# A change to a kernel

A Trainium2 kernel in raw Bass. Each change is traced through the code before it is run; then its result is given, and at the end why.

## The inputs

From the reference program:

~~~python
D_MODEL = 1024
BATCH = 1
SEQ = 128
DEPTH = 4
DEC_BATCH = 1
DEC_SEQ = 256
PAST_LEN = 128
GRID_W = 64
N_MIXERS = 4
N_LAYERS_POOL = (DEPTH + 3) // 4
N_LAYERS_SSD = (DEPTH + 2) // 4
N_LAYERS_CONV = (DEPTH + 1) // 4
N_LAYERS_ATTN = DEPTH // 4
N_MOD = 6
EPS = 1e-6
POOL_WINDOWS = (2, 4, 8, 16)
POOL_GROUP = D_MODEL // len(POOL_WINDOWS)
SSD_D_INNER = 2 * D_MODEL
SSD_HEAD_DIM = 64
SSD_HEADS = SSD_D_INNER // SSD_HEAD_DIM
SSD_GROUPS = 8
SSD_STATE = 128
SSD_CONV = 3
SSD_CHUNK = 128
SSD_GN = SSD_GROUPS * SSD_STATE
SSD_CONV_DIM = SSD_D_INNER + 2 * SSD_GN
SSD_IN_DIM = SSD_D_INNER + SSD_CONV_DIM + 2 * SSD_HEADS
CONF_KERNEL = 31
ATTN_HEADS = 8
ATTN_KV_HEADS = 2
ATTN_HEAD_DIM = 128
ROPE_THETA = 10000.0
Q_BLOCK = 128
FFN_DIM = 2816
FFN_CONV = 3
kernel_name = 'hybrid_diffusion_prefix_trunk_step'
~~~

The reference program's inputs, by name, type and shape:

~~~text
x_prompt: float32 [1, 128, 1024]
x_sample: float32 [1, 256, 1024]
state_ssd: float32 [1, 1, 2, 32, 64, 128]
cache_k: float32 [1, 1, 128, 2, 128]
cache_v: float32 [1, 1, 128, 2, 128]
c: float32 [1, 1024]
c_ctx: float32 [1024]
w_mod: float32 [4, 1024, 6144]
b_mod: float32 [4, 6144]
norm_g: float32 [4, 4, 1024]
pool_w: float32 [1, 4, 256, 256]
pool_scale: float32 [1, 1024]
ssd_w_in: float32 [1, 1024, 6208]
ssd_conv_w: float32 [1, 3, 4096]
ssd_conv_b: float32 [1, 4096]
ssd_dt_bias: float32 [1, 2, 32]
ssd_a_log: float32 [1, 2, 32]
ssd_d: float32 [1, 2, 32]
ssd_norm_g: float32 [1, 2048]
ssd_w_out: float32 [1, 2048, 1024]
conf_w_in: float32 [1, 1024, 2048]
conf_b_in: float32 [1, 2048]
conf_dw: float32 [1, 31, 1024]
conf_dw_b: float32 [1, 1024]
conf_ln_g: float32 [1, 1024]
conf_ln_b: float32 [1, 1024]
conf_w_out: float32 [1, 1024, 1024]
conf_b_out: float32 [1, 1024]
attn_w_qkv: float32 [1, 1024, 1536]
attn_q_g: float32 [1, 128]
attn_k_g: float32 [1, 128]
attn_w_o: float32 [1, 1024, 1024]
ffn_w_in: float32 [4, 1024, 5632]
ffn_dw: float32 [4, 3, 5632]
ffn_dw_b: float32 [4, 5632]
ffn_w_out: float32 [4, 2816, 1024]
~~~

## The kernel

This version passes the check below. Parts that the changes do not touch are left out, as marked.

~~~python
from contextlib import ExitStack
import numpy as np
import concourse.bass as bass
from concourse import mybir
F32 = mybir.dt.float32
F32R = mybir.dt.float32r
BF16 = mybir.dt.bfloat16
ALU = mybir.AluOpType
ACT = mybir.ActivationFunctionType
AX = mybir.AxisListType
P = 128
D = 1024
KD = D // P
CTX, LAT = 128, 256
LAT0 = CTX + 1
COLS = CTX + 1 + LAT + 1
AT = [0, LAT0, LAT0 + P]
# ... lines 18 to 20 left out
DEPTH = 4
# ... lines 22 to 27 left out
INNER = 2048
SSD_HEADS, HEAD = 32, 64
GROUPS, STATE = 8, 128
HPG = SSD_HEADS // GROUPS
GW = HPG * HEAD
KI = INNER // P
CONV_TILES = KI + 2 * GROUPS
# ... lines 35 to 40 stand in the diff
CGAP = REACH + CTX + REACH + 1 + LAT + REACH
# ... lines 42 to 49 left out
C_DWB, C_LNG, C_LNB, C_ALL = (C_BIN + k * KD for k in (2, 3, 4, 5))
AH, AKV, AD = 8, 2, 128
REP = AH // AKV
PAST = 128
# ... lines 54 to 58 left out
A_COS, A_SIN, A_PERM, A_G, A_V, A_ALL = 0, LAT, 2 * LAT, 2 * LAT + AD, 2 * LAT + AD + 2, 2 * LAT + AD + 2 + AKV * AD
SLOTS = 4
WIDE = 1024
# ... lines 62 to 74 left out
class Linear:
    def __init__(self, name, chunks, width=WIDE):
        self.name, self.chunks, self.width = name, chunks, width
def plan():
# ... lines 79 to 85 stand in the diff
        if l == 3:
            order += [Linear("qk", QK), Linear("v", 2), Linear("attn_out", KD)]
        order += [Linear(f"ffn_in{l}", FFN_TILES), Linear(f"ffn_out{l}", KF)]
# ... lines 89 to 91 left out
        s.n0, s.conv0 = n, conv
# ... lines 93 to 100 left out
def mod_plan():
    total = 6 * DEPTH
    phases = [list(range(START_VECTORS))]
    while phases[-1][-1] + 1 < total:
        first = phases[-1][-1] + 1
        phases.append(list(range(first, min(first + END_VECTORS, total))))
    slot, uses, before, last, count = [], [], [], {}, {}
# ... lines 108 to 116 left out
def build_trunk(nc, a, out):
    lin, order, owner, dve_at = plan()
    phases, mod_slot, mod_uses, mod_before = mod_plan()
    chunks = len(owner)
    with ExitStack() as ctx:
        def sb(name, shape, dt=F32, stack=ctx):
            return stack.enter_context(nc.sbuf_tensor(name, shape, dt))
        def sem(name):
            return ctx.enter_context(nc.semaphore(name))
        x = sb("x", [P, 3, D])
        h_hi = sb("h_hi", [P, KD, COLS], F32R)
        h_lo = sb("h_lo", [P, KD, COLS], F32R)
# ... lines 129 to 131 left out
        w_hi = sb("w_hi", [P, SLOTS, WIDE], F32R)
        w_lo = sb("w_lo", [P, SLOTS, WIDE], F32R)
        mod_raw = sb("mod_raw", [P, 2, 2 * D])
        gb = sb("gb", [P, 2, D])
        rowc = sb("rowc", [P, D])
        junk = sb("junk", [P, D], BF16)
        ident = sb("ident", [P, P])
        ones = sb("ones", [P, P])
        tri = sb("tri", [P, 2, P])
# ... lines 141 to 183 left out
        with ExitStack() as part:
            zt = sb("zt", [P, KI, COLS], F32, part)
            xbc = sb("xbc", [P, CONV_TILES, COLS], F32, part)
            state0 = sb("state0", [P, 2, 2, GW], F32, part)
# ... lines 188 to 194 stand in the diff
            y_lo = sb("y_lo", [P, KI, COLS], F32R, part)
# ... lines 196 to 206 left out
        with ExitStack() as part:
# ... lines 208 to 218 left out
            row_max = sb("row_max", [P, 2], F32, part)
# ... lines 220 to 225 stand in the diff
        flat_gb = gb[:, :, :].rearrange("p s n -> p (s n)")
        flat_wk = wk[:, :, :].rearrange("p s n -> p (s n)")
# ... lines 228 to 236 stand in the diff
        to_end = flat_stage[:, 512:704].rearrange("p (c h) -> p c h", c=3)
        full_decay = flat_stage[:, 704:896].rearrange("p (c h) -> p c h", c=3)
        state1 = by_dir(flat_stage[:, 896:1408])
        cb_mask = by_dir(flat_stage[:, 1408:1664])
        dt_columns = flat_stage[0:NDT, 1408:1408 + COLS]
# ... lines 242 to 246 left out
        pair = [ctx.enter_context(nc.psum_tensor(f"pair{i}", [P, 1024], F32)) for i in range(4)]
        def bank(i):
            return pair[i // 2][:, i % 2 * 512:(i % 2 + 1) * 512]
# ... lines 250 to 255 left out
        def tile_bank(j):
            return bank((j + 2) % 4)
# ... lines 258 to 267 left out
        w_used = sem("w_used")
        mod_loaded = [sem(f"mod_loaded{i}") for i in range(MOD_SLOTS)]
        mod_used = sem("mod_used")
# ... lines 271 to 284 left out
        weighed = sem("weighed")
# ... lines 286 to 292 left out
        h_lo_dve = sem("h_lo_dve")
# ... lines 294 to 299 left out
        conv_done = sem("conv_done")
# ... lines 301 to 304 left out
        evac = sem("evac")
# ... lines 306 to 308 left out
        dt_pe = sem("dt_pe")
        dt_act = sem("dt_act")
# ... lines 311 to 320 stand in the diff
        s_xend = sem("s_xend")
        s_cs = sem("s_cs")
        s_state = sem("s_state")
        s_taken = sem("s_taken")
        s_y = sem("s_y")
# ... lines 326 to 331 stand in the diff
        y_hi_ready = sem("y_hi_ready")
# ... lines 333 to 379 left out
        att_lo = sem("att_lo")
# ... lines 381 to 387 stand in the diff
            return s.width if s.name.startswith("conf") else s.width // 2
        def event(t, c):
            return 3 * t + c
# ... lines 391 to 395 left out
        def wait_out(engine, t, c):
            if c < 2:
                engine.wait_ge(out_done, 2 * t + c + 1)
            else:
                engine.wait_ge(w_used, lin[OUT[t]].n0 + lin[OUT[t]].chunks)
        def steps():
            for g in range(GROUPS):
# ... lines 403 to 408 stand in the diff
            return [(0, 1), (0,), (1,)][c]
# ... lines 410 to 415 left out
        def end_pieces(t):
            return range(first_piece(t + 1), first_piece(t + 1) + MOD_PIECES * len(phases[t + 1])) if t < 7 else range(0)
# ... lines 418 to 435 left out
            def did(self, ins):
                ins.then_inc(self.sem, 1)
                self.n += 1
                return self.n
            def wait(self, n=None):
                self.engine.wait_ge(self.sem, self.n if n is None else n)
        @block.sync
        def _(sp):
# ... lines 444 to 450 left out
            def load_to(n):
                while done[0] < n:
                    m = done[0]
                    s = owner[m]
                    if m >= SLOTS:
                        sp.wait_ge(w_low_pool, m - SLOTS + 1)
                        sp.wait_ge(w_low_dve, dve_at[m - SLOTS])
                    sp.dma_start(raw[:, m % SLOTS, 0:s.width], a[s.name][m - s.n0]).then_inc(w_loaded[m % SLOTS], 16)
                    done[0] += 1
# ... lines 460 to 495 left out
            sp.wait_ge(rows_ready, 3)
# ... lines 497 to 515 stand in the diff
                sp.wait_ge(s_out, 3 * GROUPS)
            def g_read(i):
                return (MOD_BYTES * (i + 1) - 1) // (8 * COLS)
            for n, s in enumerate(order[1:], 1):
# ... lines 520 to 526 left out
                elif s.name.startswith("ffn_out"):
                    l = int(s.name[-1])
                    t = 2 * l + 1
                    for k in range(s.chunks):
                        load_to(s.n0 + k + 1)
                        if t < 7:
# ... lines 533 to 535 left out
                            for i in range(6):
                                if k == min(g_read(i) + 7, KF - 1):
                                    sp.wait_ge(w_used, s.n0 + g_read(i) + 1)
                                    load_ends(t, 2 + i)
# ... lines 540 to 557 stand in the diff
                    load_ends(2, *range(MOD_SLOTS, 12))
                elif s.name == "conf_in":
# ... lines 560 to 595 left out
        def _(pool):
            done = [0]
            def low_to(n):
                while done[0] < min(n, chunks):
                    m = done[0]
                    w = low_split(owner[m])
                    pool.wait_ge(w_rounded, m + 1)
                    pool.tensor_tensor(w_lo[:, m % SLOTS, 0:w], raw[:, m % SLOTS, 0:w],
                                       w_hi[:, m % SLOTS, 0:w].bitcast(F32), ALU.subtract).then_inc(w_low_pool, 1)
                    done[0] += 1
# ... lines 606 to 626 left out
            for d in range(2):
                sign = -1 if d else 1
# ... lines 629 to 635 stand in the diff
                        pool.wait_ge(s_state, u)
                    for d in state_dirs(c):
                        h0 = d * SSD_HEADS + g * HPG
                        ins = pool.tensor_tensor(x_end[:, d, :].rearrange("p (h q) -> p h q", h=HPG), xt,
# ... lines 640 to 642 left out
                    if u >= SCAN_SLOTS:
                        pool.wait_ge(s_y, u - SCAN_SLOTS + 1)
                    for d in range(2):
                        h0 = d * SSD_HEADS + g * HPG
                        pool.tensor_tensor(x_dt[u % SCAN_SLOTS][:, d, :].rearrange("p (h q) -> p h q", h=HPG), xt,
# ... lines 648 to 655 stand in the diff
                                [P, HPG, P]), ALU.mult).then_inc(s_cs, 1)
# ... lines 657 to 664 stand in the diff
                        pool.tensor_tensor(ssd_sum, ssd_sq[:, 0, :], ssd_sq[:, 1, :], ALU.add).then_inc(y_sq_added, 1)
                    elif m:
                        pool.wait_ge(y_sq_added, m - 1)
                        pool.tensor_tensor(ssd_sum, ssd_sum, ssd_sq[:, m % 4, :], ALU.add).then_inc(y_sq_added, 1)
# ... lines 669 to 695 left out
            def rope_pool():
                n0 = lin["qk"].n0
                pool.wait_ge(attn_loaded, 32)
                for i, t in enumerate(QK_ORDER):
                    low_to(n0 + i + 5)
                    pool.wait_ge(qk_normed, i + 1)
                    to = q_turned[:, t, :] if t < AH else k_all[:, t - AH, PAST:]
                    pool.tensor_tensor(to, qkv[:, t, LAT0:LAT0 + LAT], attn_tab[:, A_COS:A_COS + LAT],
                                       ALU.mult).then_inc(qk_cos, 1)
            low_to(lin["pool"].n0 + 2)
# ... lines 706 to 717 stand in the diff
                    low_to(lin["conf_out"].n0 + KD)
# ... lines 719 to 727 left out
        def _(act):
            done = [0]
            def round_to(n):
                while done[0] < min(n, chunks):
                    m = done[0]
                    w = owner[m].width
                    act.wait_ge(w_loaded[m % SLOTS], 16 * (m // SLOTS + 1))
                    if m >= SLOTS:
                        act.wait_ge(w_used, m - SLOTS + 1)
                    act.activation(w_hi[:, m % SLOTS, 0:w], raw[:, m % SLOTS, 0:w], ACT.Copy).then_inc(w_rounded, 1)
                    done[0] += 1
# ... lines 739 to 806 left out
            def ffn_in(l):
                s = lin[f"ffn_in{l}"]
                p0 = l * PAIRS
                for j in range(FFN_TILES):
# ... lines 811 to 815 left out
                    act.activation(acc[:, j % 4, :], tile_bank(j)[:, 0:COLS], ACT.Identity, scale=taps[:, l, j, 1:2],
                                   bias=taps[:, l, j, 3:4]).then_inc(acc_ready, 1)
# ... lines 818 to 825 left out
            def ssd_conv():
                s = lin["ssd_conv"]
                for j in range(CONV_TILES):
                    act.wait_ge(w_used, s.n0 + j + 1)
                    act.activation(xbc[:, j, :], tile_bank(j)[:, 0:COLS], ACT.Identity, scale=ssd_taps[:, j, 1:2],
                                   bias=ssd_taps[:, j, 3:4]).then_inc(acc_ready, 1)
# ... lines 832 to 834 left out
                    if j:
                        act.wait_ge(conv_done, s.conv0 + j)
# ... lines 837 to 858 stand in the diff
                        act.wait_ge(s_state, u - 1)
# ... lines 860 to 897 stand in the diff
            def conf_mix():
                s = lin["conf_in"]
                act.wait_ge(conf_loaded, 16)
                act.activation(tap_hi[:, :], conf_tab[:, CONV_DVE * TAPS31:KD * TAPS31], ACT.Copy).then_inc(tap_hi_ready, 1)
# ... lines 902 to 1022 left out
            for k in range(KD):
                act.wait_ge(pooled, k + 1)
                act.activation(h_hi[:, k, :], bank(6 + k % 2)[:, 0:COLS], ACT.Copy).then_inc(pooled_hi, 1)
            transition(0, lin["ffn_in0"].n0)
# ... lines 1027 to 1038 stand in the diff
                    round_to(lin["conf_out"].n0 + KD)
# ... lines 1040 to 1062 left out
        def _(vec):
# ... lines 1064 to 1066 left out
            def low_to(n):
                while done[0] < min(n, chunks):
                    m = done[0]
                    s = owner[m]
                    w0, w1 = low_split(s), s.width
                    if w0 < w1:
                        vec.wait_ge(w_rounded, m + 1)
                        vec.tensor_tensor(w_lo[:, m % SLOTS, w0:w1], raw[:, m % SLOTS, w0:w1],
                                          w_hi[:, m % SLOTS, w0:w1].bitcast(F32), ALU.subtract).then_inc(w_low_dve, 1)
                    done[0] += 1
# ... lines 1077 to 1204 left out
            def ssd_conv():
                s = lin["ssd_conv"]
                for j in range(CONV_TILES):
# ... lines 1208 to 1210 left out
                    vec.scalar_tensor_tensor(out=xbc[:, j, 1:COLS], in0=b[:, 0:COLS - 1], scalar=ssd_taps[:, j, 0:1],
                                             in1=xbc[:, j, 1:COLS], op0=ALU.mult, op1=ALU.add).then_inc(tap_first, 1)
                    vec.wait_ge(tap_first, c + 1)
# ... lines 1214 to 1220 stand in the diff
                    n[0] += 1
                    ins.then_inc(z_dt, 1)
                    vec.wait_ge(z_dt, n[0])
                r, v, mag, e, q = (rowc[:, j * 192:(j + 1) * 192] for j in range(5))
                v3 = v.rearrange("p (c h) -> p c h", c=3)
                vec.wait_ge(dt_pe, 1)
                link(vec.tensor_tensor(v3, bank(6)[:, 0:192].rearrange("p (c h) -> p c h", c=3),
                                       dt_rows[:, 0, :].unsqueeze(1).broadcast_to([P, 3, NDT]), ALU.add))
                link(vec.tensor_scalar(mag, v, -1.0, None, ALU.mult))
                link(vec.tensor_tensor(mag, mag, v, ALU.max))
                vec.wait_ge(dt_act, 2)
                link(vec.tensor_scalar(r, e, 2.0, None, ALU.add))
                link(vec.reciprocal(r, r))
                link(vec.tensor_tensor(r, r, e, ALU.mult))
                link(vec.tensor_tensor(mag, r, r, ALU.mult))
                link(vec.tensor_scalar(q, mag, 1.0 / 15, None, ALU.mult))
                for k in (13, 11, 9, 7, 5, 3):
                    link(vec.scalar_tensor_tensor(out=q, in0=q, scalar=1.0 / k, in1=mag, op0=ALU.add, op1=ALU.mult))
                link(vec.scalar_tensor_tensor(out=q, in0=q, scalar=1.0, in1=r, op0=ALU.add, op1=ALU.mult))
                link(vec.tensor_scalar(v, v, 0.0, None, ALU.max))
                flat_dt = dtv[:, :, :].rearrange("p c h -> p (c h)")
                link(vec.scalar_tensor_tensor(out=flat_dt, in0=q, scalar=2.0, in1=v, op0=ALU.mult, op1=ALU.add))
# ... lines 1243 to 1254 stand in the diff
                link(vec.tensor_tensor(to_end, to_end, dtv[:, :, :], ALU.mult))
                assert n[0] == DT_DVE
            def scan_dve():
# ... lines 1258 to 1260 left out
                def output(g, c, u):
                    vec.wait_ge(s_y, u + 1)
                    c0 = AT[c]
                    for t in range(2):
                        k = 2 * g + t
                        ins = vec.scalar_tensor_tensor(
# ... lines 1267 to 1272 left out
                def take_state(g, c, u):
# ... lines 1274 to 1285 left out
                    n = ch.did(vec.tensor_tensor(
                        state1[:, d, :].rearrange("p (h q) -> p h q", h=HPG),
                        state0[:, g % 2, d, :].rearrange("p (h q) -> p h q", h=HPG),
                        full_decay[:, c, h0:h0 + HPG].unsqueeze(2).broadcast_to([P, HPG, HEAD]), ALU.mult))
# ... lines 1290 to 1295 stand in the diff
                    vec.wait_ge(s_copied, u + 1)
                    if u:
# ... lines 1298 to 1325 stand in the diff
            def ssd_end():
                n0 = lin["ssd_out"].n0
                vec.wait_ge(s_out, 3 * GROUPS)
                vec.wait_ge(s_y, 3 * GROUPS)
                def y_low(m):
                    vec.wait_ge(y_hi_ready, m + 1)
                    vec.scalar_tensor_tensor(out=y_lo[:, m, :], in0=xbc[:, m, :], scalar=ssd_cols[:, 2, m:m + 1],
# ... lines 1333 to 1343 stand in the diff
            def conf_mix():
# ... lines 1345 to 1368 left out
                for m in range(KD + 2):
                    if m < KD:
                        vec.tensor_tensor(convolved[:, m, :], convolved[:, m, :], ln_inv, ALU.mult).then_inc(ln_scaled, 1)
                    if m >= 2:
                        t = m - 2
                        vec.wait_ge(mid_hi, t + 1)
                        for c0, w, k in STREAMS:
                            ins = vec.tensor_tensor(h_lo[:, t, c0:c0 + w],
# ... lines 1377 to 1469 left out
            for l in range(DEPTH):
                if l == 1:
# ... lines 1472 to 1480 stand in the diff
                    low_to(lin["conf_out"].n0 + KD)
# ... lines 1482 to 1496 left out
        def _(ten):
            def chunk_ready(n):
                ten.wait_ge(w_low_pool, n + 1)
                ten.wait_ge(w_low_dve, dve_at[n])
            def mod_piece(p):
# ... lines 1502 to 1507 left out
                for k in range(2):
                    for q in range(4):
                        ins = ten.matmul(to[32 * q:32 * q + 32, :], cond32[:, 2 * j + k, :], w[:, k, :, q, :],
                                         start=j == 0 and k == 0, stop=j == MOD_PIECES - 1 and k == 1,
                                         skip_group_check=True)
# ... lines 1513 to 1521 left out
            def turn_unit(t, c):
# ... lines 1523 to 1527 left out
                for k in range(KD):
# ... lines 1529 to 1540 stand in the diff
                ten.wait_ge(h_lo_dve, event(t, c) + 1)
            def fill(t, first, last):
                ten.wait_ge(weighed, event(t, 0) + 1)
# ... lines 1544 to 1557 left out
            def out_part(hi, lo, k, n, c, first, last):
                cols = slice(AT[c], AT[c] + P)
# ... lines 1560 to 1602 left out
            def ffn_out(l):
                s = lin[f"ffn_in{l}"]
                def free(c):
                    if c < 2:
                        ten.wait_ge(conv_done, s.conv0 + FFN_TILES - 2 * c)
# ... lines 1608 to 1626 stand in the diff
                        ten.wait_ge(s_out, u - 1)
                    ten.wait_ge(s_w, 2 * u + 2)
                    ten.wait_ge(s_xdt, 2 * u + 2)
                    if c:
                        ten.wait_ge(s_cs, 2 * v + 2)
                        ten.wait_ge(s_taken, 3 * g + 3)
                        ten.wait_ge(state_loaded[g % 2], 16 * (g // 2 + 1))
                    b = bank(4 + u % 2)
# ... lines 1635 to 1641 stand in the diff
                                terms.append((st, c_scaled[v % 2][:, d, ws]))
                        for n, (lhs, rhs) in enumerate(terms):
                            ins = ten.matmul(o, lhs, rhs, start=n == 0, stop=n == len(terms) - 1)
                    ins.then_inc(s_y, 1)
# ... lines 1646 to 1656 left out
                for g, c, u, v in steps():
# ... lines 1658 to 1661 left out
                    cols = slice(c0, c0 + P)
                    ten.transpose(b[:, 0:P], xbc[:, KI + g, cols], ident[:, :])
                    for t in range(2):
# ... lines 1665 to 1703 stand in the diff
                def ready(k):
                    ten.wait_ge(y_lo_ready, k + 1)
                    if k == KI - TAIL:
                        ten.wait_ge(y_sq_added, KI - 1)
                        for c in range(3):
                            ins = ten.matmul(bank(6)[:, c:c + 1], ssd_sum[:, AT[c]:AT[c] + P], ones[:, 0:1], start=True,
                                             stop=True, skip_group_check=True)
                        ins.then_inc(y_sum, 1)
# ... lines 1712 to 1718 stand in the diff
                in_start(3)
# ... lines 1720 to 1723 left out
                for t in range(CONV_PE):
# ... lines 1725 to 1728 left out
                    for k in range(TAPS31):
                        ten.wait_ge(diag_ready, t * TAPS31 + k + 1)
                        first, last = k == 0, k == TAPS31 - 1
# ... lines 1732 to 1992 left out
    state = np.ascontiguousarray(np.asarray(r["out_state"]).transpose(1, 2, 0)).reshape(1, 1, 2, SSD_HEADS, HEAD, STATE)
# ... lines 1994 to 1996 left out
~~~

## The check

Each version is built for the chip and then run in the instruction-level simulator with its race detector on. The run must end, and the outputs must be finite and agree with the reference within bounds. A version can fail by a data race, a semaphore race, a deadlock, NaN or inf, wrong values, a read of memory that it has not written, or a refusal by the build. The simulator fills memory that was never written with NaN and refuses most reads of bytes that still belong to an earlier tile. The race detector takes semaphore waits and drains, with what follows from them, as order. Queue order serves between TensorE's matmuls and transposes, except in the row-tile case below; on another engine it does not order a compute instruction's write after an earlier compute instruction's read, whatever the distance. It also counts as data races, when nothing orders them, two engines on one PSUM bank and 32-partition quadrant, reads included; two matmuls from different row tiles of one tiling mode into one bank and quadrant; and two Pool instructions in which different Q7 cores both read or both write the same 16 partitions, the cores being counted from each operand's start partition. A wait on an engine's compute instruction covers its earlier compute instructions. Most reads of SBUF or PSUM bytes last written under another tensor's name are refused, padding included.

## Change 1, to the kernel above

~~~diff
--- before.py
+++ after.py
@@ -35,6 +35,9 @@
 NDT = 2 * SSD_HEADS
 SCAN_LAG = 2
 SCAN_SLOTS = SCAN_LAG + 1
+SEG_SLOTS = 4
+Z_FIRST = 6
+Z_STEPS = 22
 DT_DVE = 20
 TAPS31 = 31
 REACH = TAPS31 // 2
@@ -79,7 +82,7 @@
     order = [Linear("pool", 2)]
     for l in range(DEPTH):
         if l == 1:
-            order += [Linear("ssd_conv", CONV_TILES), Linear("ssd_z", KI), Linear("ssd_dt", 1, KD * NDT),
+            order += [Linear("ssd_conv", CONV_TILES), Linear("ssd_dt", 1, KD * NDT), Linear("ssd_z", KI),
                       Linear("ssd_out", KI)]
         if l == 2:
             order += [Linear("conf_in", 2 * KD), Linear("conf_out", KD)]
@@ -188,7 +191,6 @@
             dtv = sb("dtv", [P, 3, NDT], F32, part)
             adt = sb("adt", [P, 3, NDT], F32, part)
             neg_cum = sb("neg_cum", [P, 3, NDT], F32, part)
-            back_cum = sb("back_cum", [P, 3, SSD_HEADS], F32, part)
         with ExitStack() as part:
             y_hi = sb("y_hi", [P, KI, COLS], F32R, part)
             sb("y_between", [P, KI, COLS], F32, part)
@@ -220,6 +222,7 @@
             neg_max = sb("neg_max", [P, 2], F32, part)
             row_sum = sb("row_sum", [P, 2], F32, part)
             inv_sum = sb("inv_sum", [P, 2], F32, part)
+        cum_dram = nc.dram_tensor("cum_dram", [2, 3, 2, GROUPS, HPG, P], F32, kind="Internal").ap()
         rows_dram = nc.dram_tensor("rows_dram", [2 + 2 * DEPTH, 16 * P], F32, kind="Internal").ap()
         g_hi, g_lo = g[:, :, 0, :], g[:, :, 1, :]
         flat_mod = mod_raw[:, :, :].rearrange("p s n -> p (s n)")
@@ -228,9 +231,10 @@
         flat_stage = stage[:, :, :, :].rearrange("p s k n -> p (s k n)")
         def by_dir(ap):
             return ap.rearrange("p (d n) -> p d n", d=2)
-        decay = [by_dir(flat_mod[:, k * 1024:(k + 1) * 1024]) for k in range(SCAN_SLOTS)]
-        c_scaled = [by_dir(flat_mod[:, 3072:4096]), by_dir(flat_gb[:, 1024:2048])]
-        turned = flat_gb[:, 0:1024].rearrange("p (u n) -> p u n", u=2)
+        decay = [by_dir(flat_mod[:, k * 1024:(k + 1) * 1024]) for k in range(SEG_SLOTS)]
+        c_scaled = [by_dir(flat_gb[:, k * 1024:(k + 1) * 1024]) for k in range(2)]
+        turned = rowc[:, :].rearrange("p (u n) -> p u n", u=2)
+        cum_rows = flat_wk[0:NDT, 0:2 * 3 * P].rearrange("p (k c n) -> p k c n", k=2, c=3)
         x_dt = [by_dir(flat_wk[:, k * 512:(k + 1) * 512]) for k in range(SCAN_SLOTS)]
         x_end = by_dir(flat_wk[:, 1536:2048])
         state_new = by_dir(flat_stage[:, 0:512])
@@ -311,10 +315,12 @@
         xbc_ready = sem("xbc_ready")
         s_turned = sem("s_turned")
         s_copied = sem("s_copied")
-        s_cum = sem("s_cum")
-        s_cexp = sem("s_cexp")
         s_seg = sem("s_seg")
-        s_seg_back = sem("s_seg_back")
+        s_least = sem("s_least")
+        cum_ready = sem("cum_ready")
+        cum_stored = sem("cum_stored")
+        seg_loaded = [sem(f"seg_loaded{i}") for i in range(SEG_SLOTS)]
+        rise_loaded = [sem(f"rise_loaded{i}") for i in range(2)]
         s_exp = sem("s_exp")
         s_w = sem("s_w")
         s_xdt = sem("s_xdt")
@@ -326,6 +332,7 @@
         s_out = sem("s_out")
         state_loaded = [sem(f"state_loaded{i}") for i in range(2)]
         state_stored = sem("state_stored")
+        z_silu = sem("z_silu")
         yz_ready = sem("yz_ready")
         y_sq_ready = sem("y_sq_ready")
         y_sq_added = sem("y_sq_added")
@@ -381,7 +388,7 @@
         block = ctx.enter_context(nc.Block())
         CONSTS = 6
         LOADS0 = 16 * 9
-        EVAC_Z, EVAC_DT = 0, KI
+        EVAC_DT, EVAC_Z = 0, 1
         EVAC_CONF = KI + 1
         EVAC_QK = EVAC_CONF + 2 * KD
         def low_split(s):
@@ -403,6 +410,10 @@
                 for c in range(3):
                     yield g, c, 3 * g + c, 2 * g + c - 1
         ALL_STEPS = list(steps())
+        def z_made(u):
+            return divmod(Z_FIRST * KD + min((KI - Z_FIRST) * KD, (KI - Z_FIRST) * KD * (u + 1) // Z_STEPS), KD)
+        def z_bank(m):
+            return bank((2, 3, 7)[m % 3])
         def latent_step(v):
             return 3 * (v // 2) + 1 + v % 2
         def state_dirs(c):
@@ -497,19 +508,32 @@
             load_ends(0, *range(START_SLOTS, MOD_SLOTS))
             load_to(lin["ffn_in0"].n0 + SLOTS)
             load_ends(0, *range(MOD_SLOTS, 12))
+            def heads_rows(kind, c, g):
+                return cum_dram[kind, c, :, g, :, :].rearrange("d h n -> d (h n)").unsqueeze(0).broadcast_to([P, 2, HPG * P])
             def scan_traffic():
-                for g in range(GROUPS):
-                    if g >= 2:
-                        sp.wait_ge(s_y, 3 * (g - 2) + 3)
-                        sp.wait_ge(s_taken, 3 * (g - 2) + 3)
+                z0 = lin["ssd_z"].n0
+                load_to(z0 + SLOTS + Z_FIRST)
+                sp.wait_ge(weighed, event(1, 2) + 1)
+                sp.wait_ge(mod_used, end_pieces(1)[-1] + 1)
+                sp.wait_ge(cum_stored, 32)
+                for g, c, u, v in steps():
+                    if u >= SEG_SLOTS:
+                        sp.wait_ge(s_y, u - SEG_SLOTS + 1)
+                    sp.dma_start(decay[u % SEG_SLOTS], heads_rows(0, c, g)).then_inc(seg_loaded[u % SEG_SLOTS], 16)
+                    if c:
+                        if v >= 2:
+                            sp.wait_ge(s_y, latent_step(v - 2) + 1)
+                        sp.dma_start(c_scaled[v % 2], heads_rows(1, c, g)).then_inc(rise_loaded[v % 2], 16)
                     else:
-                        sp.wait_ge(h_lo_dve, event(1, 2) + 1)
-                        sp.wait_ge(mod_used, end_pieces(1)[-1] + 1)
-                    sp.dma_start(state0[:, g % 2, :, :], a["state_in"][:, :, g * GW:(g + 1) * GW]
-                                 ).then_inc(state_loaded[g % 2], 16)
-                    if g >= 1:
-                        sp.wait_ge(s_taken, 3 * (g - 1) + 1)
-                        sp.dma_start(out["state"][:, :, (g - 1) * GW:g * GW], state_new).then_inc(state_stored, 16)
+                        if g >= 2:
+                            sp.wait_ge(s_y, 3 * (g - 2) + 3)
+                            sp.wait_ge(s_taken, 3 * (g - 2) + 3)
+                        sp.dma_start(state0[:, g % 2, :, :], a["state_in"][:, :, g * GW:(g + 1) * GW]
+                                     ).then_inc(state_loaded[g % 2], 16)
+                        if g:
+                            sp.wait_ge(s_taken, 3 * (g - 1) + 1)
+                            sp.dma_start(out["state"][:, :, (g - 1) * GW:g * GW], state_new).then_inc(state_stored, 16)
+                    load_to(z0 + z_made(u)[0] + SLOTS)
                 sp.wait_ge(s_taken, 3 * (GROUPS - 1) + 1)
                 sp.dma_start(out["state"][:, :, (GROUPS - 1) * GW:], state_new).then_inc(state_stored, 16)
                 sp.wait_ge(state_stored, 16 * GROUPS)
@@ -540,18 +564,18 @@
                     if t < 7:
                         load_to(order[n + 1].n0 + SLOTS)
                         load_ends(t, *range(MOD_SLOTS, 12))
+                elif s.name == "ssd_z":
+                    scan_traffic()
                 elif s.name == "ssd_out":
                     load_to(s.n0 + SLOTS)
-                    scan_traffic()
                     load_gate(2)
                     load_ends(2, 0, 1)
                     load_to(s.n0 + 13)
                     sp.wait_ge(w_used, s.n0 + 6)
                     load_ends(2, 2, 7)
-                    load_to(s.n0 + 15)
+                    load_to(s.n0 + s.chunks)
                     sp.wait_ge(y_lo_ready, KI)
                     load_ends(2, 4, 5, 6)
-                    load_to(s.n0 + s.chunks)
                     sp.wait_ge(w_used, s.n0 + 11)
                     load_ends(2, 3, 8)
                     load_to(order[n + 1].n0 + SLOTS)
@@ -629,7 +653,10 @@
                 pool.affine_select(out=tri[:, d, :], in_=tri[:, d, :], compare_op=ALU.is_ge, fill=0.0, base=0,
                                    pattern=[[sign, P]], channel_multiplier=-sign).then_inc(consts, 1)
             def scan_pool():
+                z0 = lin["ssd_z"].n0
+                pool.wait_ge(cum_stored, 32)
                 for g, c, u, v in steps():
+                    low_to(z0 + z_made(u - 1)[0] + SLOTS)
                     pool.wait_ge(s_copied, u + 1)
                     xt = turned[:, u % 2, P:P + GW].rearrange("p (h q) -> p h q", h=HPG)
                     if u:
@@ -648,8 +675,8 @@
                                            dtv[:, c, h0:h0 + HPG].unsqueeze(2).broadcast_to([P, HPG, HEAD]),
                                            ALU.mult).then_inc(s_xdt, 1)
                     if c:
+                        pool.wait_ge(rise_loaded[v % 2], 16 * (v // 2 + 1))
                         for d in range(2):
-                            pool.wait_ge(s_cexp, 2 * v + d + 1)
                             cs = c_scaled[v % 2][:, d, :].rearrange("p (h i) -> p h i", h=HPG)
                             c0 = AT[c]
                             pool.tensor_tensor(cs, cs, xbc[:, KI + GROUPS + g, c0:c0 + P].unsqueeze(1).broadcast_to(
@@ -657,8 +684,7 @@
             def ssd_end():
                 n0 = lin["ssd_out"].n0
                 for m in range(KI):
-                    if m + 3 < KI:
-                        low_to(n0 + m + 3)
+                    low_to(n0 + min(m + 3, KI))
                     pool.wait_ge(y_sq_ready, m + 1)
                     if m == 1:
                         pool.wait_ge(state_stored, 16 * GROUPS)
@@ -706,12 +732,10 @@
             transition(0, lin["ffn_in0"].n0)
             for l in range(DEPTH):
                 if l == 1:
-                    low_to(lin["ssd_dt"].n0 + 1)
+                    low_to(lin["ssd_z"].n0 + Z_FIRST)
                     pool.wait_ge(z_dt, DT_DVE)
                     scan_pool()
-                    low_to(lin["ssd_out"].n0 + 3)
                     ssd_end()
-                    low_to(lin["ssd_out"].n0 + KI)
                     transition(2, lin["ffn_in1"].n0)
                 if l == 2:
                     conf_pool()
@@ -837,22 +861,45 @@
                         act.activation(xbc[:, j - 1, :], xbc[:, j - 1, :], ACT.Silu).then_inc(xbc_ready, 1)
                 act.wait_ge(conv_done, s.conv0 + CONV_TILES)
                 act.activation(xbc[:, CONV_TILES - 1, :], xbc[:, CONV_TILES - 1, :], ACT.Silu).then_inc(xbc_ready, 1)
-            def ssd_z_dt():
+            def z_evac(m):
                 s = lin["ssd_z"]
-                for m in range(KI):
-                    act.wait_ge(w_used, s.n0 + m + 1)
-                    act.activation(zt[:, m, :], tile_bank(m)[:, 0:COLS], ACT.Silu).then_inc(evac, 1)
-                    round_to(s.n0 + m + 5)
+                act.wait_ge(w_used, s.n0 + m + 1)
+                act.activation(zt[:, m, :], z_bank(m)[:, 0:COLS], ACT.Copy).then_inc(evac, 1)
+                round_to(s.n0 + m + 5)
+            def dt_prepare():
                 act.wait_ge(w_used, lin["ssd_dt"].n0 + 1)
-                act.activation(dt_columns, tile_bank(KI)[0:NDT, 0:COLS], ACT.Copy).then_inc(evac, 1)
-            def dt_prepare():
+                act.activation(dt_columns, bank(7)[0:NDT, 0:COLS], ACT.Copy).then_inc(evac, 1)
+                round_to(lin["ssd_dt"].n0 + 5)
                 act.activation(rowc[:, 960:1024], dt_rows[:, 1, :], ACT.Exp).then_inc(dt_act, 1)
+                z_evac(0)
                 act.wait_ge(z_dt, 3)
                 act.activation(rowc[:, 576:768], rowc[:, 384:576], ACT.Exp, scale=-1.0).then_inc(dt_act, 1)
+                for m in range(1, 4):
+                    z_evac(m)
+                act.wait_ge(dt_pe, 2)
+                rows = bank(4)[0:NDT, 0:3 * P].rearrange("p (c n) -> p c n", c=3)
+                act.activation(cum_rows[:, 0, :, :], rows, ACT.Copy).then_inc(cum_ready, 1)
+                act.activation(cum_rows[:, 1, :, :], rows, ACT.Exp).then_inc(cum_ready, 1)
+                for k in range(2):
+                    act.wait_ge(cum_ready, k + 1)
+                    act.dma_start(cum_dram[k, :, :, :, :, :].rearrange("c d g h n -> (d g h) c n"),
+                                  cum_rows[:, k, :, :]).then_inc(cum_stored, 16)
                 act.wait_ge(z_dt, DT_DVE - 1)
                 act.activation(to_end, to_end, ACT.Exp).then_inc(dt_act, 1)
                 act.activation(full_decay, full_decay, ACT.Exp).then_inc(dt_act, 1)
+                for m in range(4, Z_FIRST):
+                    z_evac(m)
             def scan_act():
+                evacuated = Z_FIRST
+                def segments(g, c, u):
+                    act.wait_ge(seg_loaded[u % SEG_SLOTS], 16 * (u // SEG_SLOTS + 1))
+                    for d in range(2):
+                        for h in range(HPG):
+                            w = decay[u % SEG_SLOTS][:, d, h * P:(h + 1) * P]
+                            col = d * SSD_HEADS + g * HPG + h
+                            ins = act.activation(w, w, ACT.Identity, bias=neg_cum[:, c, col:col + 1])
+                    ins.then_inc(s_seg, 1)
+                segments(0, 0, 0)
                 for g, c, u, v in steps():
                     act.wait_ge(s_turned, u + 1)
                     if u >= 2:
@@ -860,38 +907,27 @@
                         act.wait_ge(s_xdt, 2 * (u - 1))
                         act.wait_ge(s_w, 2 * (u - 2) + 2)
                     act.activation(turned[:, u % 2, :], bank(u % 2), ACT.Copy).then_inc(s_copied, 1)
-                    if c:
-                        if v >= 2:
-                            act.wait_ge(s_y, latent_step(v - 2) + 1)
-                        for d in range(2):
-                            act.wait_ge(s_cum, 2 * u + d + 1)
-                            act.activation(c_scaled[v % 2][:, d, :], bank(2 + d), ACT.Exp).then_inc(s_cexp, 1)
-                    if u >= SCAN_SLOTS:
-                        act.wait_ge(s_y, u - SCAN_SLOTS + 1)
-                    act.wait_ge(s_cum, 2 * u + 2)
-                    for h in range(HPG):
-                        hs = slice(h * P, (h + 1) * P)
-                        ins = act.activation(decay[u % SCAN_SLOTS][:, 1, hs], bank(3)[:, hs], ACT.Relu, scale=-1.0,
-                                             bias=back_cum[:, c, g * HPG + h:g * HPG + h + 1])
-                    ins.then_inc(s_seg_back, 1)
-                    for d in range(2):
-                        if d:
-                            act.wait_ge(s_seg_back, u + 1)
-                        else:
-                            act.wait_ge(s_seg, u + 1)
-                        w = decay[u % SCAN_SLOTS][:, d, :]
-                        act.activation(w, w, ACT.Exp, scale=-1.0 if d else 1.0).then_inc(s_exp, 1)
+                    act.wait_ge(s_least, u + 1)
+                    w = decay[u % SEG_SLOTS][:, 0, :]
+                    act.activation(w, w, ACT.Exp).then_inc(s_exp, 1)
+                    if u + 1 < len(ALL_STEPS):
+                        segments(*ALL_STEPS[u + 1][:3])
+                    while evacuated < z_made(u)[0]:
+                        z_evac(evacuated)
+                        evacuated += 1
             def ssd_end():
                 n0 = lin["ssd_out"].n0
+                act.activation(zt[:, 0, :], zt[:, 0, :], ACT.Silu).then_inc(z_silu, 1)
                 for m in range(KI):
+                    if m + 1 < KI:
+                        act.activation(zt[:, m + 1, :], zt[:, m + 1, :], ACT.Silu).then_inc(z_silu, 1)
                     act.wait_ge(yz_ready, m + 1)
                     if m >= 4:
                         act.wait_ge(y_sq_added, m - 4 if m > 4 else 1)
                     act.activation(ssd_sq[:, m % 4, :], xbc[:, m, :], ACT.Square).then_inc(y_sq_ready, 1)
                     act.activation(y_hi[:, m, :], xbc[:, m, :], ACT.Identity, scale=ssd_cols[:, 2, m:m + 1]
                                    ).then_inc(y_hi_ready, 1)
-                    if m + 3 < KI:
-                        round_to(n0 + m + 3)
+                    round_to(n0 + min(m + 3, KI))
                 act.wait_ge(y_sum, 1)
                 act.activation(ssd_std[:, :], bank(6)[:, 0:3], ACT.Sqrt, scale=1.0 / INNER,
                                bias=eps_col[:, 0:1]).then_inc(ssd_std_ready, 1)
@@ -1027,12 +1063,9 @@
             for l in range(DEPTH):
                 if l == 1:
                     ssd_conv()
-                    ssd_z_dt()
                     dt_prepare()
                     scan_act()
-                    round_to(lin["ssd_out"].n0 + 3)
                     ssd_end()
-                    round_to(lin["ssd_out"].n0 + KI)
                     transition(2, lin["ffn_in1"].n0)
                 if l == 2:
                     conf_mix()
@@ -1214,7 +1247,7 @@
                     vec.scalar_tensor_tensor(out=xbc[:, j, 0:COLS - 1], in0=b[:, 1:COLS], scalar=ssd_taps[:, j, 2:3],
                                              in1=xbc[:, j, 0:COLS - 1], op0=ALU.mult, op1=ALU.add).then_inc(conv_done, 1)
                     low_to(s.n0 + j + 5)
-                low_to(lin["ssd_dt"].n0 + 1)
+                low_to(lin["ssd_z"].n0 + 4)
             def dt_prepare():
                 n = [0]
                 def link(ins):
@@ -1243,12 +1276,12 @@
                 link(vec.scalar_tensor_tensor(out=adt[:, :, :], in0=rowc[:, 960:1024].unsqueeze(1).broadcast_to([P, 3, NDT]),
                                               scalar=-1.0, in1=dtv[:, :, :], op0=ALU.mult, op1=ALU.mult))
                 assert n[0] == DT_DVE - 2
+                low_to(lin["ssd_z"].n0 + Z_FIRST)
                 vec.wait_ge(dt_pe, 2)
-                cum = bank(7)[:, 0:192].rearrange("p (c h) -> p c h", c=3)
-                total = bank(7)[:, 192:384].rearrange("p (c h) -> p c h", c=3)
+                cum = bank(5)[:, 0:192].rearrange("p (c h) -> p c h", c=3)
+                total = bank(5)[:, 192:384].rearrange("p (c h) -> p c h", c=3)
                 ch.did(vec.tensor_scalar(neg_cum[:, :, :], cum, -1.0, None, ALU.mult))
                 ch.did(vec.tensor_copy(full_decay, total))
-                ch.did(vec.tensor_copy(back_cum[:, :, :], cum[:, :, SSD_HEADS:]))
                 ch.wait()
                 link(vec.tensor_tensor(to_end, full_decay, neg_cum[:, :, :], ALU.add))
                 vec.wait_ge(dt_act, 4)
@@ -1290,6 +1323,12 @@
                     ch.wait(n)
                     vec.tensor_tensor(state1[:, d, :], state1[:, d, :], bank(6)[:, d * GW:(d + 1) * GW],
                                       ALU.add).then_inc(s_taken, 1)
+                def least(u):
+                    vec.wait_ge(s_seg, u + 1)
+                    w = decay[u % SEG_SLOTS]
+                    vec.tensor_tensor(w[:, 0, :], w[:, 0, :], w[:, 1, :], ALU.min).then_inc(s_least, 1)
+                z0 = lin["ssd_z"].n0
+                least(0)
                 for g, c, u, v in steps():
                     if u:
                         take_state(*ALL_STEPS[u - 1][:3])
@@ -1298,28 +1337,19 @@
                         vec.wait_ge(s_w, 2 * u)
                     for d in range(2):
                         ch.did(vec.tensor_tensor(cb_mask[:, d, :], turned[:, u % 2, P + GW:], tri[:, d, :], ALU.mult))
-                    masks = ch.n
-                    if u >= SCAN_SLOTS:
-                        vec.wait_ge(s_y, u - SCAN_SLOTS + 1)
-                    vec.wait_ge(s_cum, 2 * u + 1)
-                    if c:
-                        vec.wait_ge(s_cexp, 2 * v + 1)
-                    for h in range(HPG):
-                        col = g * HPG + h
-                        ins = vec.tensor_scalar(decay[u % SCAN_SLOTS][:, 0, h * P:(h + 1) * P], bank(2)[:, h * P:(h + 1) * P],
-                                                neg_cum[:, c, col:col + 1], 0.0, ALU.add, ALU.min)
-                        if h == HPG - 1:
-                            ins.then_inc(s_seg, 1)
-                        else:
-                            ch.did(ins)
-                    ch.wait(masks)
-                    for d in range(2):
-                        vec.wait_ge(s_exp, 2 * u + d + 1)
-                        w = decay[u % SCAN_SLOTS][:, d, :].rearrange("p (h i) -> p h i", h=HPG)
-                        vec.tensor_tensor(w, w, cb_mask[:, d, :].unsqueeze(1).broadcast_to([P, HPG, P]),
-                                          ALU.mult).then_inc(s_w, 1)
+                    ch.wait()
+                    vec.wait_ge(s_exp, u + 1)
+                    w = decay[u % SEG_SLOTS].rearrange("p d (h i) -> p d h i", h=HPG)
+                    for d in (1, 0):
+                        if d == 0:
+                            vec.wait_ge(s_w, 2 * u + 1)
+                        vec.tensor_tensor(w[:, d, :, :], w[:, 0, :, :], cb_mask[:, d, :].unsqueeze(1).broadcast_to(
+                            [P, HPG, P]), ALU.mult).then_inc(s_w, 1)
+                    if u + 1 < len(ALL_STEPS):
+                        least(u + 1)
                     if u >= SCAN_LAG:
                         output(*ALL_STEPS[u - SCAN_LAG][:3])
+                    low_to(z0 + z_made(u)[0] + SLOTS)
                 take_state(*ALL_STEPS[-1][:3])
                 for step in ALL_STEPS[-SCAN_LAG:]:
                     output(*step[:3])
@@ -1333,11 +1363,11 @@
                                              in1=y_hi[:, m, :].bitcast(F32), op0=ALU.mult, op1=ALU.subtract
                                              ).then_inc(y_lo_ready, 1)
                 for m in range(KI):
+                    vec.wait_ge(z_silu, m + 1)
                     vec.tensor_tensor(xbc[:, m, :], xbc[:, m, :], zt[:, m, :], ALU.mult).then_inc(yz_ready, 1)
                     if m:
                         y_low(m - 1)
-                    if m + 3 < KI:
-                        low_to(n0 + m + 3)
+                    low_to(n0 + min(m + 3, KI))
                 y_low(KI - 1)
                 vec.wait_ge(ssd_std_ready, 1)
                 vec.reciprocal(ssd_inv[:, :], ssd_std[:, :]).then_inc(ssd_inv_ready, 1)
@@ -1472,9 +1502,7 @@
                     ssd_conv()
                     dt_prepare()
                     scan_dve()
-                    low_to(lin["ssd_out"].n0 + 3)
                     ssd_end()
-                    low_to(lin["ssd_out"].n0 + KI)
                     transition(2, lin["ffn_in1"].n0)
                 if l == 2:
                     conf_mix()
@@ -1529,12 +1557,14 @@
                     ins = ten.transpose(pair[3][:, k * P:(k + 1) * P], wk[:, e % 2, k * P:(k + 1) * P], ident[:, :])
                     if k % 4 == 3:
                         ins.then_inc(unit_turned, 1)
+            def tile_part(to, n, w, cols, k):
+                wh, wl = (v[:, n % SLOTS, k * w:(k + 1) * w] for v in (w_hi, w_lo))
+                ten.matmul(to, wh, h_hi[:, k, cols], start=k == 0, stop=False, skip_group_check=True)
+                ten.matmul(to, wh, h_lo[:, k, cols], start=False, stop=False, skip_group_check=True)
+                return ten.matmul(to, wl, h_hi[:, k, cols], start=False, stop=k == KD - 1, skip_group_check=True)
             def tile(to, n, w, cols):
                 for k in range(KD):
-                    wh, wl = (v[:, n % SLOTS, k * w:(k + 1) * w] for v in (w_hi, w_lo))
-                    ten.matmul(to, wh, h_hi[:, k, cols], start=k == 0, stop=False, skip_group_check=True)
-                    ten.matmul(to, wh, h_lo[:, k, cols], start=False, stop=False, skip_group_check=True)
-                    ins = ten.matmul(to, wl, h_hi[:, k, cols], start=False, stop=k == KD - 1, skip_group_check=True)
+                    ins = tile_part(to, n, w, cols, k)
                 return ins
             def unit_there(t, c):
                 ten.wait_ge(h_lo_pool, event(t, c) + 1)
@@ -1608,19 +1638,43 @@
                 def ready(k):
                     ten.wait_ge(g_lo_ready, l * PAIRS + k + 1)
                 out_product(lin[f"ffn_out{l}"], 2 * l + 1, g_hi, g_lo, ready, free)
+            def z_part(m, k):
+                z = lin["ssd_z"]
+                if k == 0:
+                    if m < 2:
+                        ten.wait_ge(conv_done, lin["ssd_conv"].conv0 + CONV_TILES - 3 + m)
+                    else:
+                        ten.wait_ge(evac, EVAC_Z + m - 2 if m > 2 else EVAC_DT + 1)
+                    chunk_ready(z.n0 + m)
+                ins = tile_part(z_bank(m)[:, 0:COLS], z.n0 + m, P, slice(0, COLS), k)
+                if k == KD - 1:
+                    ins.then_inc(w_used, 1)
+            def z_tiles(first, last):
+                for m in range(first, last):
+                    for k in range(KD):
+                        z_part(m, k)
             def dt_prepare():
+                dt = lin["ssd_dt"]
+                chunk_ready(dt.n0)
+                tile(bank(7)[0:NDT, 0:COLS], dt.n0, NDT, slice(0, COLS)).then_inc(w_used, 1)
+                z_tiles(0, 1)
                 ten.wait_ge(evac, EVAC_DT + 1)
                 for c in range(3):
                     ins = ten.transpose(bank(6)[:, c * NDT:(c + 1) * NDT], dt_columns[:, AT[c]:AT[c] + P],
                                         ident[0:NDT, 0:NDT])
                 ins.then_inc(dt_pe, 1)
+                z_tiles(1, 4)
                 ten.wait_ge(z_dt, DT_DVE - 2)
-                cum = bank(7)[:, 0:192].rearrange("p (c h) -> p c h", c=3)
+                cum = bank(5)[:, 0:192].rearrange("p (c h) -> p c h", c=3)
                 for d in range(2):
                     hs = slice(d * SSD_HEADS, (d + 1) * SSD_HEADS)
+                    for c in range(3):
+                        ten.matmul(bank(4)[hs, c * P:(c + 1) * P], adt[:, c, hs], tri[:, d, :], start=True, stop=True,
+                                   skip_group_check=True)
                     ten.matmul(cum[:, :, hs], tri[:, d, :], adt[:, :, hs], start=True, stop=True, skip_group_check=True)
-                ten.matmul(bank(7)[:, 192:384], ones[:, :], adt[:, :, :].rearrange("p c h -> p (c h)"),
+                ten.matmul(bank(5)[:, 192:384], ones[:, :], adt[:, :, :].rearrange("p c h -> p (c h)"),
                            start=True, stop=True, skip_group_check=True).then_inc(dt_pe, 1)
+                z_tiles(4, Z_FIRST)
             def scan_pe():
                 def output(g, c, u, v):
                     if u >= 2:
@@ -1635,7 +1689,7 @@
                     for h in range(HPG):
                         o = b[HEAD * (h % 2):HEAD * (h % 2 + 1), h // 2 * P:(h // 2 + 1) * P]
                         hs, ws = slice(h * HEAD, (h + 1) * HEAD), slice(h * P, (h + 1) * P)
-                        terms = [(x_dt[u % SCAN_SLOTS][:, d, hs], decay[u % SCAN_SLOTS][:, d, ws]) for d in range(2)]
+                        terms = [(x_dt[u % SCAN_SLOTS][:, d, hs], decay[u % SEG_SLOTS][:, d, ws]) for d in range(2)]
                         if c:
                             for d in range(2):
                                 st = state0[:, g % 2, d, hs] if d == c - 1 else state1[:, d, hs]
@@ -1665,39 +1719,25 @@
                         ten.transpose(b[:, (t + 1) * P:(t + 2) * P], xbc[:, 2 * g + t, cols], ident[:, :])
                     ten.matmul(b[:, 3 * P:], xbc[:, KI + g, cols], xbc[:, KI + GROUPS + g, cols],
                                start=True, stop=True).then_inc(s_turned, 1)
+                    now, then = (KD * m + k for m, k in (z_made(u - 1), z_made(u)))
+                    for i in range(now, (now + then) // 2):
+                        z_part(*divmod(i, KD))
                     if u:
                         states((u - 1) % 3, u - 1)
-                    for d in range(2):
-                        if u:
-                            ten.wait_ge((s_seg, s_seg_back)[d], u)
-                        for h in range(HPG):
-                            col = d * SSD_HEADS + g * HPG + h
-                            ins = ten.matmul(bank(2 + d)[:, h * P:(h + 1) * P],
-                                             adt[:, c, col:col + 1].broadcast_to([P, P]), tri[:, d, :],
-                                             start=True, stop=True, skip_group_check=True)
-                        ins.then_inc(s_cum, 1)
+                    for i in range((now + then) // 2, then):
+                        z_part(*divmod(i, KD))
                     if u >= SCAN_LAG:
                         output(*ALL_STEPS[u - SCAN_LAG])
                 states(2, 3 * GROUPS - 1)
                 for step in ALL_STEPS[-SCAN_LAG:]:
                     output(*step)
             def ssd():
-                conv, z, dt = lin["ssd_conv"], lin["ssd_z"], lin["ssd_dt"]
+                conv = lin["ssd_conv"]
                 in_start(1)
                 for j in range(CONV_TILES):
                     if j >= 4:
                         ten.wait_ge(conv_done, conv.conv0 + j - 3)
                     in_tile(conv, j, 1)
-                for m in range(KI):
-                    if m < 4:
-                        ten.wait_ge(conv_done, conv.conv0 + CONV_TILES - 3 + m)
-                    else:
-                        ten.wait_ge(evac, EVAC_Z + m - 3)
-                    chunk_ready(z.n0 + m)
-                    tile(tile_bank(m)[:, 0:COLS], z.n0 + m, P, slice(0, COLS)).then_inc(w_used, 1)
-                chunk_ready(dt.n0)
-                ten.wait_ge(evac, EVAC_Z + KI - 3)
-                tile(tile_bank(KI)[0:NDT, 0:COLS], dt.n0, NDT, slice(0, COLS)).then_inc(w_used, 1)
                 dt_prepare()
                 scan_pe()
                 sums = lin["ssd_out"]
@@ -1712,7 +1752,7 @@
                 def free(c):
                     ten.wait_ge(s_out, 3 * GROUPS)
                     ten.wait_ge(s_taken, 3 * GROUPS)
-                    ten.wait_ge(s_exp, 6 * GROUPS)
+                    ten.wait_ge(evac, EVAC_Z + KI)
                 out_product(sums, 2, y_hi, y_lo, ready, free)
             def conf():
                 s = lin["conf_in"]
~~~

### Trace

1. Hunks in diff order.
 - Constants SEG_SLOTS 4, Z_FIRST 6, Z_STEPS 22.
 - ssd_dt moves before ssd_z.
 - back_cum goes; `cum_dram` comes.
 - decay gets four slots over flat_mod, c_scaled moves to gb, turned to rowc, cum_rows to wk.
 - Semaphores s_cum, s_cexp, s_seg_back go; s_least, cum_ready, cum_stored, seg_loaded, rise_loaded, z_silu come. EVAC_DT=0, EVAC_Z=1.
 - SP: scan_traffic moves to ssd_z and loads segments, rises, states and weights.
 - Pool, Act, Vector: low and round calls spread over the scan; the segment minimum; a late Silu.
 - PE: z tiles in banks 2, 3, 7, split over steps; cumulative sums in banks 4 and 5.
 - `free` waits evac instead of s_exp.

2. Meaning of the minimum. Segments become cum_i - cum_j for both directions. adt is negative, so the forward one is at most 0 for i>=j, and there the backward one is at least 0; for i<j the roles swap. `ALU.min` therefore picks the direction that tri keeps, and at i=j both are about 0. One exp then serves both masks. Values hold up to rounding.

3. DRAM layout. PE writes `bank(4)[hs, ...]` from adt[:, c, hs] and tri[:, d, :], so row 32d+head holds cum over i. Storing through "(d g h) c n" matches [2,3,2,8,4,128], and `heads_rows` reads [2,512] broadcast to 128 partitions, the shape of decay. Copy and Exp each increment cum_ready, and each DMA waits k+1. SP waits `cum_stored, 32`, the full count of both. Pool waits it too before x_dt overwrites cum_rows.

4. PSUM entering z. The last conv tiles 28 and 29 used banks 2 and 3; z 0 waits conv_done 29 and z 1 waits 30, exactly those tiles. z 2 takes bank 7 after evac 1, the dt copy. z 3 waits evac 2 (z 0), z 15 waits 14 (z 12). The dt tile in bank 7 follows the PE's earlier waits for the turned h units. Do banks 0 and 1 lose a wait, since z no longer waits conv_done 31 and 32? PE waits z_dt 18, a Vector instruction behind all of ssd_conv, and this covers them.

5. Banks 4 and 5. Both are written after z_dt 18, Act reads 4, Vector reads 5. No group accumulates across the repeated start flags, so the bank-wide clearing of has_written bits that the Trainium skill's PSUM page describes costs nothing. Output 0 reuses bank 4 after s_w 2, which follows s_exp and so Act's read.

6. Weights before the scan. Act rounds dt.n0+5 = z0+4 after w_used of dt; z_evac(m) rounds to z0+m+5, whose last chunk needs w_used z0+m+1, already waited. SP loads to z0+10; chunk z0+9 needs lows of z0+5, given by Pool's and Vector's `low_to(z0 + 6)`. Vector's needs rounded z0+5, made at z_evac(1). No loop appears.

7. Scan, first trip. z_made(-1)=(6,0), z_made(0)=(6,3). PE emits s_turned 1 and then waits for chunk z0+6, which Vector lowers only at the end of its step 0. Does that step need the PE? It needs s_copied, s_exp and `least(1)`, hence s_seg 2 and seg slot 1; SP issues that DMA without any s_y. It closes.

8. Middle trip u=9, g=3, c=0. Act step 8 needs segment 9: SP waits s_y 6, output 5, in PE step 7. The state load waits s_y 6 and s_taken 6; the store waits s_taken 7, from take_state(6) in Vector step 7. Segment 10 is wanted in Act step 9, after those. Rise v=2 (u=4) waits s_y 2, output 1 in PE step 3. SP stays ahead.

9. Last trips. z_made(21)=(16,0), so PE ends z at step 21, Act evacuates z 15 and rounds z0+20 = ssd_out+4; Pool and Vector reach the same count at the next or same step. Splits such as 80*(u+1)//22 advance at most four parts, below one tile, so Vector's previous low_to of z_made(u-1)[0]+4 covers PE.

10. Overwrites in decay. The d=1 product writes w1, which `least` read earlier on Vector; s_least to Act and s_exp back orders it. d=0 waits `s_w, 2 * u + 1`. A DMA into slot u%4 waits s_y u-3, output u-4, the slot's last reader. c_scaled uses latent_step(v-2)+1 likewise. The first loads over mod_raw and gb follow mod_used, weighed and cum_stored.

11. turned in rowc. dt_prepare's last rowc read precedes z_dt 19, waited by Act before its first turned copy. Reuse waits on s_w, s_xdt and s_state remain.

12. Late Silu: Act reads zt that Act wrote. The Trainium skill warns that a same-engine read after write is not safe alone. Is there a returning wait? z 0 to 12 are waited by PE through evac at z m+3, and Act then waits w_used of that tile. z 13 to 15 are waited by `evac, EVAC_Z + KI` in free; Act's rounding of ssd_out chunk 4 at m=2 waits w_used of chunk 0, behind free, while Silu of zt 13 comes at m=12. y_hi overlays zt, but y_hi[m] follows yz_ready m+1, and zt[m+1] is other bytes.

13. ssd_end progress. Rounding chunk 15 now happens at m=13 and waits w_used of chunk 11. PE's wait on y_sq_added 15 sits at k=KI-TAIL. TAIL is left out; a tail that stays resident in four slots cannot exceed 4, which puts that wait at k=12 or later. Chunk 11 needs y_lo 12, made in Vector's m=12, whose low_to(15) needs only Act's m=12. SP's load of chunk 15 needs low of chunk 11, done by m=9. It closes on that reading.

14. `free` dropping s_exp: Act reads bank 0 and 1 at u=22 and 23, possibly after evac 17. s_out 24 comes from Vector after s_copied 24, so those reads are covered; banks 2 and 3 by evac.

15. Forecast: every traced access closes. The riskiest is the in-place Silu on zt, closed by evac 17 in `free` and Act's w_used waits; the unseen TAIL and out_product leave some doubt. A pass is expected.

Verdict before the run: it passes the check (chance of passing: 77 in 100).

### Result

The version passed the check. It also gave the right result on a Trainium2 chip.

## Why change 1 passed

A near version produced NaN or inf:

~~~text
NonfiniteError: dt.float32@mod_raw_set+640:[[4096, 128], [1, 128]]_acted has 3930 nonfinite elements, 23.98681640625%
~~~

From that version to this one (the hunks that bear on the fault; 5 others are left out):

~~~diff
--- before.py
+++ after.py
@@ -316,4 +316,6 @@
         s_turned = sem("s_turned")
         s_copied = sem("s_copied")
+        s_seg = sem("s_seg")
+        s_least = sem("s_least")
         cum_ready = sem("cum_ready")
         cum_stored = sem("cum_stored")
@@ -891,4 +892,13 @@
             def scan_act():
                 evacuated = Z_FIRST
+                def segments(g, c, u):
+                    act.wait_ge(seg_loaded[u % SEG_SLOTS], 16 * (u // SEG_SLOTS + 1))
+                    for d in range(2):
+                        for h in range(HPG):
+                            w = decay[u % SEG_SLOTS][:, d, h * P:(h + 1) * P]
+                            col = d * SSD_HEADS + g * HPG + h
+                            ins = act.activation(w, w, ACT.Identity, bias=neg_cum[:, c, col:col + 1])
+                    ins.then_inc(s_seg, 1)
+                segments(0, 0, 0)
                 for g, c, u, v in steps():
                     act.wait_ge(s_turned, u + 1)
@@ -898,11 +908,9 @@
                         act.wait_ge(s_w, 2 * (u - 2) + 2)
                     act.activation(turned[:, u % 2, :], bank(u % 2), ACT.Copy).then_inc(s_copied, 1)
-                    act.wait_ge(seg_loaded[u % SEG_SLOTS], 16 * (u // SEG_SLOTS + 1))
-                    for d in range(2):
-                        for h in range(HPG):
-                            w = decay[u % SEG_SLOTS][:, d, h * P:(h + 1) * P]
-                            col = d * SSD_HEADS + g * HPG + h
-                            ins = act.activation(w, w, ACT.Exp, bias=neg_cum[:, c, col:col + 1])
-                        ins.then_inc(s_exp, 1)
+                    act.wait_ge(s_least, u + 1)
+                    w = decay[u % SEG_SLOTS][:, 0, :]
+                    act.activation(w, w, ACT.Exp).then_inc(s_exp, 1)
+                    if u + 1 < len(ALL_STEPS):
+                        segments(*ALL_STEPS[u + 1][:3])
                     while evacuated < z_made(u)[0]:
                         z_evac(evacuated)
@@ -1316,5 +1324,10 @@
                     vec.tensor_tensor(state1[:, d, :], state1[:, d, :], bank(6)[:, d * GW:(d + 1) * GW],
                                       ALU.add).then_inc(s_taken, 1)
+                def least(u):
+                    vec.wait_ge(s_seg, u + 1)
+                    w = decay[u % SEG_SLOTS]
+                    vec.tensor_tensor(w[:, 0, :], w[:, 0, :], w[:, 1, :], ALU.min).then_inc(s_least, 1)
                 z0 = lin["ssd_z"].n0
+                least(0)
                 for g, c, u, v in steps():
                     if u:
@@ -1326,9 +1339,13 @@
                         ch.did(vec.tensor_tensor(cb_mask[:, d, :], turned[:, u % 2, P + GW:], tri[:, d, :], ALU.mult))
                     ch.wait()
-                    for d in range(2):
-                        vec.wait_ge(s_exp, 2 * u + d + 1)
-                        w = decay[u % SEG_SLOTS][:, d, :].rearrange("p (h i) -> p h i", h=HPG)
-                        vec.scalar_tensor_tensor(out=w, in0=w, scalar=1.0, in1=cb_mask[:, d, :].unsqueeze(1).broadcast_to(
-                            [P, HPG, P]), op0=ALU.min, op1=ALU.mult).then_inc(s_w, 1)
+                    vec.wait_ge(s_exp, u + 1)
+                    w = decay[u % SEG_SLOTS].rearrange("p d (h i) -> p d h i", h=HPG)
+                    for d in (1, 0):
+                        if d == 0:
+                            vec.wait_ge(s_w, 2 * u + 1)
+                        vec.tensor_tensor(w[:, d, :, :], w[:, 0, :, :], cb_mask[:, d, :].unsqueeze(1).broadcast_to(
+                            [P, HPG, P]), ALU.mult).then_inc(s_w, 1)
+                    if u + 1 < len(ALL_STEPS):
+                        least(u + 1)
                     if u >= SCAN_LAG:
                         output(*ALL_STEPS[u - SCAN_LAG][:3])
@@ -1673,5 +1690,5 @@
                         o = b[HEAD * (h % 2):HEAD * (h % 2 + 1), h // 2 * P:(h // 2 + 1) * P]
                         hs, ws = slice(h * HEAD, (h + 1) * HEAD), slice(h * P, (h + 1) * P)
-                        terms = [(x_dt[u % SCAN_SLOTS][:, d, hs], decay[u % SCAN_SLOTS][:, d, ws]) for d in range(2)]
+                        terms = [(x_dt[u % SCAN_SLOTS][:, d, hs], decay[u % SEG_SLOTS][:, d, ws]) for d in range(2)]
                         if c:
                             for d in range(2):
~~~

The easiest break is overflow in the exponent. `tri` keeps half of each direction's differences cum_i − cum_j. In the other half the difference is positive and can be large.

Here `segments` writes both directions with `ACT.Identity`. `least` then takes `ALU.min` of the two. `adt` is negative, so off the diagonal one direction is at most 0 and the minimum is too; on it both are about 0. Only then does `act.activation(w, w, ACT.Exp)` run, and its result cannot overflow.

The near version ran `act.activation(w, w, ACT.Exp, bias=...)` on each direction first and clamped later with `scalar=1.0` and `op0=ALU.min`. The message names `mod_raw_set+640`, 128 by 128, `_acted`. Offset 640 is decay slot 0, d=1, h=1, an Act output. It has 3930 of 16384 elements nonfinite, 23.99%, which fits part of the unkept half. The deciding rules are arithmetic in the code and the simulator's nonfinite check, seen in the message. The later min would likely have turned inf into 1 on a chip; not run.

The near version's `decay[u % SCAN_SLOTS]` in the PE terms disagrees with the four slots written elsewhere. The message does not show it; the passing version uses `SEG_SLOTS`.

The trace in hindsight. Step 2 decided the values: it showed that the minimum picks the direction `tri` keeps and that one exp serves both. It stopped at "Values hold up to rounding" and did not say that the exp before the minimum would overflow, the near version's failure. The last step ranked the in-place Silu as riskiest instead; its ordering argument in step 12 holds. Step 13 rested on the left-out `TAIL`, with a guess of at most 4, and step 4 on left-out waits before the dt tile in bank 7. The passing run settles, for the simulator, the doubts about `TAIL` and `out_product`; the result on the chip was right as well.

To carry over. When a change moves an exp relative to a clamp or minimum in a masked decay, check the sign and size of its argument in the masked half too, because an overflow there is caught before the mask applies.
